# Contrast kernel: load, sum, clip and store schedule reworked around a three-slot SBUF ring

A Trainium2 kernel in Tile, reviewed for correctness before it was run.

## The reference

~~~python
import numpy as np
def setup_inputs():
    batch, c, h, w = 16, 3, 512, 512
    return {
        "x": np.random.rand(batch, c, h, w).astype(np.float32),
        "factor": np.float32(1.5),
    }
def reference(x: np.ndarray, factor: np.float32) -> np.ndarray:
    mean = np.mean(x, axis=(2, 3), keepdims=True)
    return np.clip(mean + factor * (x - mean), 0, 1).astype(np.float32)
import numpy as _np_drawn
_drawn = setup_inputs
def setup_inputs():
    _np_drawn.random.seed(108544168)
    return _drawn()
~~~

## The kernel before

This version passed the check below.

~~~python
from contextlib import ExitStack
import concourse.bass as bass
import concourse.tile as tile
from concourse import mybir
from concourse._compat import with_exitstack
P = 128
ROW = 16384
HALF = ROW // 2
BUFS = 3
SHORT = 2048
SUM = 4352
QUARTER = ROW // 4
@with_exitstack
def kernel_body(
    ctx: ExitStack,
    tc: tile.TileContext,
    x: bass.AP,
    factor: float,
    out: bass.AP,
):
    nc = tc.nc
    f32 = mybir.dt.float32
    Alu = mybir.AluOpType
    Act = mybir.ActivationFunctionType
    B, C, H, W = x.shape
    n_img, n_pix = B * C, H * W
    ppi = n_pix // ROW
    per_tile = P // ppi
    n_tiles = n_img // per_tile
    assert ppi * ROW == n_pix and per_tile * n_tiles == n_img
    factor = float(factor)
    wconst = (1.0 - factor) / float(n_pix)
    x_f = x.rearrange("b c h w -> (b c h w)")
    out_f = out.rearrange("b c h w -> (b c h w)")
    def dram(ap, t, c0=0, c1=ROW):
        return bass.AP(tensor=ap.tensor, offset=t * P * ROW + c0, ap=[[ROW, P], [1, c1 - c0]])
    consts = ctx.enter_context(tc.tile_pool(name="consts", bufs=1))
    xpool = ctx.enter_context(tc.tile_pool(name="xpool", bufs=1))
    small = ctx.enter_context(tc.tile_pool(name="small", bufs=1))
    psum = ctx.enter_context(tc.tile_pool(name="psum", bufs=1, space=bass.MemoryType.PSUM))
    sums = small.tile([P, 4 * n_tiles], f32, name="sums")
    bias = psum.tile([P, n_tiles], f32, name="bias")
    blockw = consts.tile([P, P], f32, name="blockw")
    blocks = blockw.rearrange("p (a b) -> p a b", b=ppi)
    nc.gpsimd.memset(blockw, wconst)
    for base, step in ((0, -ppi), (ppi - 1, ppi)):
        nc.gpsimd.affine_select(
            out=blocks,
            in_=blocks,
            compare_op=Alu.is_ge,
            fill=0.0,
            base=base,
            pattern=[[step, per_tile], [0, ppi]],
            channel_multiplier=1 if step < 0 else -1,
        )
    ring = xpool.tile([P, BUFS, ROW], f32, name="ring")
    def load(t, c0=0, c1=ROW):
        return nc.sync.dma_start(out=ring[:, t % BUFS, c0:c1], in_=dram(x_f, t, c0, c1))
    def store(queue, t, c0=0, c1=ROW):
        queue.dma_start(out=dram(out_f, t, c0, c1), in_=ring[:, t % BUFS, c0:c1])
    def add(t, col, c0, c1, c2):
        xt = ring[:, t % BUFS, :]
        own = sums[:, 4 * t + col : 4 * t + col + 2]
        part = xt[:, c1:c2]
        nc.scalar.activation(out=part, in_=part, func=Act.Copy, accum_out=own[:, 0:1])
        if c0 == c1:
            return [own[:, 0:1]]
        nc.vector.tensor_reduce(
            out=own[:, 1:2], in_=xt[:, c0:c1], axis=mybir.AxisListType.X, op=Alu.add
        )
        return [own[:, 0:1], own[:, 1:2]]
    def sum_up(t):
        if t == 0:
            return add(t, 0, 0, SUM, HALF) + add(t, 2, HALF, HALF + SUM, ROW)
        return add(t, 0, 0, SUM if t < BUFS else 0, ROW)
    def clip(t, parts, *cuts):
        xt = ring[:, t % BUFS, :]
        shift = bias[:, t : t + 1]
        for k, part in enumerate(parts):
            nc.tensor.matmul(shift, blockw, part, start=k == 0, stop=k == len(parts) - 1)
        for c0, c1 in zip((0, *cuts), (*cuts, ROW)):
            part = xt[:, c0:c1]
            nc.vector.tensor_scalar(
                out=part, in0=part, scalar1=factor, scalar2=shift, op0=Alu.mult, op1=Alu.add
            )
            nc.vector.tensor_scalar(
                out=part, in0=part, scalar1=0.0, scalar2=1.0, op0=Alu.max, op1=Alu.min
            )
    with tc.manual_schedule():
        load(0, 0, SHORT)
        load(0, SHORT, HALF)
        load(0, HALF, ROW)
        load(1)
        load(2)
        clip(0, sum_up(0), SHORT, HALF)
        store(nc.scalar, 0, 0, SHORT)
        store(nc.scalar, 0, SHORT, HALF)
        store(nc.scalar, 0, HALF, ROW)
        for t in range(1, BUFS):
            clip(t, sum_up(t))
            store(nc.scalar, t)
        for t in range(BUFS, n_tiles):
            load(t)
        clip(BUFS, sum_up(BUFS), QUARTER)
        store(nc.scalar, BUFS, 0, QUARTER)
        store(nc.sync, BUFS, QUARTER, ROW)
        for t in range(BUFS + 1, n_tiles):
            clip(t, sum_up(t))
            store(nc.sync, t)
_INS = ['x', 'factor']
_OUTS = [((16, 3, 512, 512), 'float32')]
_NUMBERS = {'factor': 1.5}
def kernel(**inputs):
    import numpy as _np
    import concourse.bacc as _bacc
    import concourse.tile as _tile
    from concourse import mybir as _mybir
    from concourse.bass_utils import run_bass_kernel_spmd as _run
    nc = _bacc.Bacc("TRN2", target_bir_lowering=False, num_devices=1)
    arrays, args = {}, []
    for name in _INS:
        if name in _NUMBERS:
            args.append(_NUMBERS[name])
            continue
        a = _np.ascontiguousarray(inputs[name])
        if a.dtype.kind in "iu":
            a = a.astype(_np.int64)
        arrays[f"in_{name}_dram"] = a
        args.append(nc.dram_tensor(f"in_{name}_dram", a.shape, _mybir.dt.from_np(a.dtype), kind="ExternalInput").ap())
    for i, (shape, dtype) in enumerate(_OUTS):
        dt = _mybir.dt.from_np(_np.dtype(dtype))
        args.append(nc.dram_tensor(f"out_{i}_dram", shape, dt, kind="ExternalOutput").ap())
    with _tile.TileContext(nc) as tc:
        kernel_body(tc, *args)
    r = _run(nc, [arrays], core_ids=[0])
    got = tuple(r.results[0][f"out_{i}_dram"] for i in range(len(_OUTS)))
    return got[0]
~~~

## The change

The kernel adjusts image contrast: it sums each image's pixels, turns the sums into a per-partition shift with a block-diagonal matmul, then scales, shifts and clamps in place. The rework issues each later load two tiles ahead, inside the main loop, rather than in one batch after the third tile. All loads go on the sync queue and all stores on the scalar queue. From tile 1 onward the summing is split between VectorE and ScalarE at column `WIDE`, and selected tiles are clipped and stored in pieces so that output starts earlier.

~~~diff
--- before.py
+++ after.py
@@ -8,8 +8,9 @@
 HALF = ROW // 2
 BUFS = 3
 SHORT = 2048
 SUM = 4352
+WIDE = 7424
 QUARTER = ROW // 4
 @with_exitstack
 def kernel_body(
     ctx: ExitStack,
@@ -54,11 +55,11 @@
             channel_multiplier=1 if step < 0 else -1,
         )
     ring = xpool.tile([P, BUFS, ROW], f32, name="ring")
     def load(t, c0=0, c1=ROW):
-        return nc.sync.dma_start(out=ring[:, t % BUFS, c0:c1], in_=dram(x_f, t, c0, c1))
-    def store(queue, t, c0=0, c1=ROW):
-        queue.dma_start(out=dram(out_f, t, c0, c1), in_=ring[:, t % BUFS, c0:c1])
+        nc.sync.dma_start(out=ring[:, t % BUFS, c0:c1], in_=dram(x_f, t, c0, c1))
+    def store(t, c0=0, c1=ROW):
+        nc.scalar.dma_start(out=dram(out_f, t, c0, c1), in_=ring[:, t % BUFS, c0:c1])
     def add(t, col, c0, c1, c2):
         xt = ring[:, t % BUFS, :]
         own = sums[:, 4 * t + col : 4 * t + col + 2]
         part = xt[:, c1:c2]
@@ -68,46 +69,47 @@
         nc.vector.tensor_reduce(
             out=own[:, 1:2], in_=xt[:, c0:c1], axis=mybir.AxisListType.X, op=Alu.add
         )
         return [own[:, 0:1], own[:, 1:2]]
-    def sum_up(t):
-        if t == 0:
-            return add(t, 0, 0, SUM, HALF) + add(t, 2, HALF, HALF + SUM, ROW)
-        return add(t, 0, 0, SUM if t < BUFS else 0, ROW)
-    def clip(t, parts, *cuts):
-        xt = ring[:, t % BUFS, :]
-        shift = bias[:, t : t + 1]
+    def shift_by(t, parts):
         for k, part in enumerate(parts):
-            nc.tensor.matmul(shift, blockw, part, start=k == 0, stop=k == len(parts) - 1)
-        for c0, c1 in zip((0, *cuts), (*cuts, ROW)):
-            part = xt[:, c0:c1]
-            nc.vector.tensor_scalar(
-                out=part, in0=part, scalar1=factor, scalar2=shift, op0=Alu.mult, op1=Alu.add
+            nc.tensor.matmul(
+                bias[:, t : t + 1], blockw, part, start=k == 0, stop=k == len(parts) - 1
             )
-            nc.vector.tensor_scalar(
-                out=part, in0=part, scalar1=0.0, scalar2=1.0, op0=Alu.max, op1=Alu.min
-            )
+    def clip(t, c0=0, c1=ROW):
+        part = ring[:, t % BUFS, c0:c1]
+        nc.vector.tensor_scalar(
+            out=part, in0=part, scalar1=factor, scalar2=bias[:, t : t + 1],
+            op0=Alu.mult, op1=Alu.add,
+        )
+        nc.vector.tensor_scalar(
+            out=part, in0=part, scalar1=0.0, scalar2=1.0, op0=Alu.max, op1=Alu.min
+        )
+    first = ((0, SHORT), (SHORT, HALF), (HALF, ROW))
+    whole = ((0, ROW),)
+    middle = ((0, QUARTER), (QUARTER, ROW))
+    last = ((0, HALF), (HALF, ROW))
+    end = n_tiles - 1
     with tc.manual_schedule():
-        load(0, 0, SHORT)
-        load(0, SHORT, HALF)
-        load(0, HALF, ROW)
-        load(1)
-        load(2)
-        clip(0, sum_up(0), SHORT, HALF)
-        store(nc.scalar, 0, 0, SHORT)
-        store(nc.scalar, 0, SHORT, HALF)
-        store(nc.scalar, 0, HALF, ROW)
+        for c0, c1 in first:
+            load(0, c0, c1)
         for t in range(1, BUFS):
-            clip(t, sum_up(t))
-            store(nc.scalar, t)
-        for t in range(BUFS, n_tiles):
             load(t)
-        clip(BUFS, sum_up(BUFS), QUARTER)
-        store(nc.scalar, BUFS, 0, QUARTER)
-        store(nc.sync, BUFS, QUARTER, ROW)
-        for t in range(BUFS + 1, n_tiles):
-            clip(t, sum_up(t))
-            store(nc.sync, t)
+        shift_by(0, add(0, 0, 0, SUM, HALF) + add(0, 2, HALF, HALF + SUM, ROW))
+        for c0, c1 in first:
+            clip(0, c0, c1)
+            store(0, c0, c1)
+        for t in range(1, end):
+            if t + 2 <= end:
+                load(t + 2)
+            shift_by(t, add(t, 0, 0, WIDE, ROW))
+            for c0, c1 in middle if t == BUFS else whole:
+                clip(t, c0, c1)
+                store(t, c0, c1)
+        shift_by(end, add(end, 0, 0, WIDE, ROW))
+        for c0, c1 in last:
+            clip(end, c0, c1)
+            store(end, c0, c1)
 _INS = ['x', 'factor']
 _OUTS = [((16, 3, 512, 512), 'float32')]
 _NUMBERS = {'factor': 1.5}
 def kernel(**inputs):
~~~

## The check

The check is the build for the chip, then a run in the instruction-level simulator with its race detector on. The run must end, and the outputs must be finite and agree with the reference within bounds. The ways it can end:

A. it passes
B. a data race: two accesses to the same memory (SBUF, PSUM or DRAM) that nothing orders, a PSUM bank conflict among them
C. a semaphore race: a wait that different increments can meet, or an increment or clear that is not ordered with a wait and can change what the wait sees
D. deadlock or hang: instructions wait on each other for ever, whether the build finds the cycle, the simulator stops, or the run times out
E. NaN or inf turns up in an output or on the way
F. wrong values: finite, but they differ from the reference by more than the check allows
G. a read of memory that was never written or still holds another tile's data, or an access out of bounds
H. the build refuses the kernel: no space, an operand or instruction that the hardware rules do not allow, or a check of the builder such as low-precision accumulation
I. the chip stops the program with an error

## The review, before the run

Shapes first. There are 48 images of 262144 pixels, so `ppi` = 16, `per_tile` = 8, `n_tiles` = 6 and `end` = 5. The ring takes 3 × 64 KiB = 192 KiB per partition, and `blockw` and `sums` add about 0.6 KiB. That fits the roughly 208 KiB usable and is unchanged.

**Ring reuse (least trusted place).** `if t + 2 <= end: load(t + 2)` runs for t = 1, 2, 3 and loads tiles 3, 4, 5 into slots 0, 1, 2.
- Load 3 is traced after all three stores of tile 0, load 4 after `store(1)`, and load 5 after `store(2)`.
- Each slot's previous readers and writers therefore come earlier in program order, so dependency tracking records the write-after-read against each store DMA. An off-by-one such as `load(t + 3)` would have overwritten live data; this index does not.
- Each tile is loaded before use: 0, 1, 2 up front, 3 at t=1, 4 at t=2, 5 at t=3.

**Deadlock.** Under `manual_schedule` each engine follows written order, and every wait points to something written earlier.
- ScalarE: act 0, act 0, stores 0a/0b/0c, act 1, store 1, and so on.
- VectorE: reduces 0, clips 0, reduce 1, clip 1, and so on.
- Sync carries only loads. Load 3 waits for stores of tile 0, which wait only for clips of tile 0. No cycle exists.

**DMA semaphores.** There are 8 loads and 10 stores, 18 in all, against eight hardware DMA lanes. If lanes are taken in turn, the reuses are L3 after L0a, S1 after L0b, L4 after L0c, S2 after L1, L5 after L2, S3a after S0a, S3b after S0b, S4 after S0c, S5a after L3 and S5b after S1. In each pair the data chain already finishes the earlier transfer first. For example, S3a needs clip 3, which needs L3, which needs all stores of tile 0. No wait can be met by mixed increments.

**PSUM bank.** `bias` holds six fp32 columns in one bank.
- The Trainium skill's PSUM page says a starting matmul clears the written bits of the whole bank but not the data. Finished columns survive, and no two accumulation groups are open together.
- The first matmul of tile t+1 needs `accum_out` from act t+1. That activation follows the last store of tile t on the scalar queue, which waits for the clips reading `bias[:, t : t + 1]`. PE writes and VectorE reads of the bank cannot overlap, even apart from the tracker's own bank dependency.

**Sums.** Tile 0 writes columns 0 to 3 of `sums`. Tile t writes columns 4t and 4t+1; the maximum is 21 of 24. Both columns are written for t ≥ 3 now that `c0 == c1` is never true, and only written columns reach `shift_by`. Nothing uninitialised is read.

**Coverage.**
- Tile 0 sums [0,4352), [4352,8192), [8192,12544), [12544,16384). Other tiles sum [0,7424) and [7424,16384). Neither has a gap or overlap.
- `first`, `middle`, `last` and `whole` each cover [0,16384) exactly once.
- `for c0, c1 in middle if t == BUFS else whole` parses as a conditional iterable; t = 3 takes two pieces.
- DRAM offsets `t * P * ROW + c0` end at 12582912, the tensor size. Stored regions are disjoint.

**In-place writes.** ScalarE's Copy rewrites [7424,16384) while VectorE reduces [0,7424), which is disjoint. Clips that overlap ScalarE's range, such as [0,8192) of the last tile, come later and take a wait on ScalarE. They also follow the matmul that needs both sums. The two in-place `tensor_scalar` steps per piece keep the earlier pattern.

**Operands and numerics.** Both engines run operations already used: fp32 reduce, Copy with accumulator, fp32 one-column matmul and PSUM pointer scalar. `wconst` still gives (1 − factor)·mean. Splitting the fp32 sum only changes rounding slightly.

Every suspicion closes on a line of code. The remaining risk is an unseen limit of the builder on waits or ordering.

A 94%, B 1.5%, C 1%, D 1%, E 0.3%, F 0.7%, G 0.5%, H 0.8%, I 0.2%

Forecast: A.

## The result

The version passed the check. It also gave the right result on a Trainium2 chip.

## Why

The riskiest place is the reuse of the three ring slots, because each later load overwrites a slot that earlier stores read. The loop issues `load(t + 2)` under `if t + 2 <= end`. With `end` = 5 it runs on trips t = 1, 2 and 3 and loads tiles 3, 4 and 5 into slots 0, 1 and 2.

In code order, the three stores of tile 0 come before the trip t = 1 that issues load 3. `store(1)` comes at the end of that trip, before load 4. `store(2)` comes at the end of trip t = 2, before load 5. Each load is therefore the waiter and each store the earlier holder. `ring` is a single tile indexed by `t % BUFS`, so these orders come from dependency tracking over its bytes, not from slot rotation.

A small slip here would change the meaning of the program. Had the line been `load(t + 3)` at the top of trip t, it would target slot `t % BUFS`, the tile about to be summed. The sum and clip traced after it would use the wrong tile, giving wrong values even with every access ordered. That variant was not run.

No cycle is possible along the queues as written. Sync holds only loads. Load 3 waits for the stores of tile 0, which wait for the clips of tile 0. Of the sync queue's work those clips need tile 0's three loads, already placed earlier on that queue. The same argument holds for loads 4 and 5 one and two tiles later.

The second place is `bias`, six fp32 columns in one PSUM bank. Each group opens with `start=k == 0`. The Trainium skill's PSUM page says such a start clears the written bits over the bank but leaves the data. Columns of finished groups are kept, and one group ends before the next begins.

The first matmul of a tile also reads the `accum_out` of that tile's activation. From tile 1 on, that activation sits on ScalarE's queue behind the previous tile's stores, which wait for the clips that read the previous column. A VectorE read of the bank and the next matmul's write are thus kept apart by data and the scalar queue's order as well as by Tile's bank tracking.

The third place is the split sum. `add(t, 0, 0, WIDE, ROW)` reduces [0, 7424) on VectorE and sums [7424, 16384) on ScalarE. The union is the whole row and the parts do not overlap. The ScalarE Copy rewrites only its own range, so it does not touch what VectorE reduces. A clip such as (0, HALF) of the last tile crosses column 7424, but it needs `bias[:, t : t + 1]`, which needs both sums. Had the end been `HALF` instead of `ROW`, the second half of the row would have gone unsummed and the mean would be wrong; that was not run.

The pieces also cover everything once. `first`, `middle`, `last` and `whole` each span 0 to ROW. Each pair `clip(t, c0, c1)` and `store(t, c0, c1)` uses the same bounds, so no store sends an unclipped column. Columns 4t and 4t+1 of `sums` are always written before `shift_by` reads them.

The evidence does not settle which of the overlapping protections was needed, since no run with one removed is shown. It also does not show how DMA semaphores were assigned, or whether the version is faster.

## On a chip

The check looks for unordered accesses, a PSUM bank conflict among them, but a simulator pass is still not a run on the chip. Two engines meeting in one PSUM bank there would, by the Trainium skill's PSUM page, raise an error and could give wrong data. Here the version also gave the right result on a Trainium2 chip, so for that run the question is closed; other timings were not run.

## The review in hindsight

The forecast was right. The deciding step was the ring count: "Load 3 is traced after all three stores of tile 0, load 4 after `store(1)`, and load 5 after `store(2)`", with loads before use counted for every tile. The PSUM step added a data chain through the scalar queue instead of relying only on the bank tracker.

Two steps rest on less than the rest. "Under `manual_schedule` each engine follows written order" was stated without support; no line printed above defines that call. The review's argument that no cycle exists rests on it, and so does the scalar-queue argument for the bank.

The semaphore pairing is conditional on "If lanes are taken in turn", which was stated as a condition but could not be confirmed. Neither changed the outcome.

## What to carry to other kernels

When a change moves loads into a loop over a hand-indexed ring, list for each load the slot it takes, the last store from that slot, and which of the two comes first in code order. Dependency tracking follows the written order, so a load traced too early gives ordered but wrong data. When a sum is split between engines, check that the ranges cover the row exactly once and that any later in-place write needs all the partial sums.
